# Transformer forward pass: differential attention, two gated FFNs, delta-rule mixer

A Trainium2 kernel in Tile, and a series of changes to it. Each change is traced through the code, then its result is given.

The kernel runs an attention layer, an FFN, a mixer with pooling and delta-rule branches, and a second FFN over 512 tokens of width 1024, held as four 128-token tiles. TensorE runs in program order under `tc.manual_schedule`, and most products are done by `mm3` as three matmuls on high and low parts made by `split`. Python tasks queued with `later` interleave the evictions, norms and transposes with the matmuls. Working tiles share one tag of 61 SBUF slots, most weights pass through the `raw`, `whi` and `wlo` tags of pool `wp`, and matmul results use eight PSUM banks. Dependencies tracked per tile order the engines, and `pin` holds chosen instructions to their program order.

## The inputs

The reference program's inputs, by name, type and shape:

~~~text
x: float32 [1, 512, 1024]
l0_norm_g: float32 [1024]
l0_w_in: float32 [1024, 8192]
l0_q_norm_g: float32 [64]
l0_k_norm_g: float32 [64]
l0_lam_q1: float32 [64]
l0_lam_k1: float32 [64]
l0_lam_q2: float32 [64]
l0_lam_k2: float32 [64]
l0_head_norm_g: float32 [128]
l0_w_out: float32 [2048, 1024]
l1_norm_g: float32 [1024]
l1_w_in: float32 [1024, 4096]
l1_lam_re: float32 [128, 64]
l1_lam_im: float32 [128, 64]
l1_log_dt: float32 [128]
l1_b_re: float32 [128, 64, 16]
l1_b_im: float32 [128, 64, 16]
l1_c_re: float32 [128, 16, 64]
l1_c_im: float32 [128, 16, 64]
l1_d: float32 [2048]
l1_w_glu: float32 [2048, 2048]
l1_b_glu: float32 [2048]
l1_w_out: float32 [2048, 1024]
c_2: float32 [1, 1024]
ada_w_2: float32 [1, 1024, 9216]
ada_b_2: float32 [1, 9216]
norm_g_2: float32 [1, 3, 1024]
ffn1_w_in_2: float32 [1, 1024, 5632]
ffn1_w_out_2: float32 [1, 2816, 1024]
ffn2_w_in_2: float32 [1, 1024, 5632]
ffn2_w_out_2: float32 [1, 2816, 1024]
mix_w_in_2: float32 [1, 1024, 6672]
conv_w_2: float32 [1, 4, 3072]
a_log_2: float32 [1, 8]
dt_bias_2: float32 [1, 8]
dn_norm_g_2: float32 [1, 128]
pool_w_2: float32 [1, 4, 128, 128]
pool_scale_2: float32 [1, 512]
pool_proj_2: float32 [1, 512, 1024]
dn_proj_2: float32 [1, 1024, 1024]
mix_w_out_2: float32 [1, 1024, 1024]
final_g_2: float32 [1024]
~~~

## The kernel

This version passes the check below. Parts that the changes do not touch are left out, as marked.

~~~python
import math
import heapq
from contextlib import ExitStack
import concourse.bass as bass
import concourse.tile as tile
from concourse import mybir
from concourse._compat import with_exitstack
F32 = mybir.dt.float32
F32R = mybir.dt.float32r
AF = mybir.ActivationFunctionType
ALU = mybir.AluOpType
AX = mybir.AxisListType
P = 128
S = 512
NT = S // P
D = 1024
KD = D // P
EPS = 1e-6
NEG = -3.0e38
DA_HEADS = 16
BRANCH = 2048
LAM0 = 0.8 - 0.6
SLOPES = [2.0 ** (-8.0 * (i + 1) / DA_HEADS) for i in range(DA_HEADS)]
FFN = 2816
KF = FFN // P
SLOTS = 61
PRIO = 200
DL = dict(ada=21.24, qk=11.18, p0=10.0, wt=6.0, o=14.0, U=10.0, hn=7.73, lev=3.5, ch=2.2, cs=25.33, po=13.74, pr=18.0, T=3.17, la=6, gs=4, gp=5, Ts=6.12, P2=150)
ORDER = ["M1", "M4", "M7", "M6", "M5", "M2", "M3"]
TOTAL = [80, 77, 80, 43]
EXTRA = [4, 0, 0, 0, 0, 1, 0, 1]
class Net:
    def __init__(self, ctx, tc, a):
        self.tc, self.nc, self.a = tc, tc.nc, a
        nc = self.nc
        pool = lambda name, bufs=1, **k: ctx.enter_context(tc.tile_pool(name=name, bufs=bufs, **k))
        self.const = pool("const")
        self.hp = pool("hp")
        self.wp = pool("wp", 4)
        self.wk = pool("wk", SLOTS)
        self.sp = pool("sp", 4)
        self.dram = pool("dram", 1, space=bass.MemoryType.DRAM)
        self.ps = pool("ps", 1, space=bass.MemoryType.PSUM)
        self.now, self.seq, self.tasks = 0.0, 0, []
        self.mod, self.ada_queue, self.ada_busy, self.scratch = {}, [], False, None
        self.ident = self.const.tile([P, P], F32, name="ident")
        self.mhalf = self.const.tile([P, 8], F32, name="mhalf")
        nc.vector.memset(self.mhalf, -0.5)
        self.x = [None] * NT
    def later(self, delay, fn):
        heapq.heappush(self.tasks, (self.now + delay, self.seq, fn))
        self.seq += 1
    def spend(self, us):
        self.now += us
        while self.tasks and self.tasks[0][0] <= self.now:
            heapq.heappop(self.tasks)[2]()
    def run_until(self, cond):
        while not cond():
            due, _, fn = heapq.heappop(self.tasks)
            self.now = max(self.now, due)
            fn()
    def mm(self, out, a, b, start=True, stop=True, onto=False):
        self.nc.tensor.matmul(out, a, b, start=start, stop=stop, skip_group_check=onto)
        n = math.prod(b.shape[1:])
        self.now += 0.00167 * n if b.dtype == F32 else max(0.107, 0.00042 * n)
    def mm3(self, out, a, b, first, last, onto=False):
        self.mm(out, a[0], b[0], first, False, onto)
        self.mm(out, a[0], b[1], False, False, onto)
        self.mm(out, a[1], b[0], False, last, onto)
    def transpose4(self, out, src):
        for j in range(4):
            self.nc.tensor.transpose(out[:, j * P:(j + 1) * P], src(j), self.ident)
            self.now += 0.11
    def bank(self, name):
        return self.ps.tile([P, 512], F32, tag="b", name=name, bufs=8)
    def tile(self, name, dt=F32):
        return self.wk.tile([P, 512], dt, tag="w", name=name)
    def split(self, hi, lo, src):
        return (self.nc.scalar.copy(hi, src),
                self.nc.vector.tensor_tensor(lo, src, hi.bitcast(F32), op=ALU.subtract))
    def raw_w(self, src, kk, nn):
        raw = self.wp.tile([P, kk, nn], F32, tag="raw", name="raw", bufs=3)
        self.nc.sync.dma_start(raw, src.rearrange("(k p) n -> p k n", p=P))
        return raw
    def load_w(self, src, kk, nn):
        return self.split_w(self.raw_w(src, kk, nn))
    def split_w(self, raw):
        _, kk, nn = raw.shape
        hi = self.wp.tile([P, kk, nn], F32R, tag="whi", name="whi")
        lo = self.wp.tile([P, kk, nn], F32R, tag="wlo", name="wlo")
        self.split(hi, lo, raw)
        return hi, lo
    def bcast(self, dst, row, eng=None):
        (eng or self.nc.gpsimd).dma_start(dst, row.unsqueeze(0).broadcast_to([P, row.shape[0]]))
    def load_x(self, t):
        self.x[t] = [self.tile("x") for _ in range(2)]
        for i in range(2):
            self.nc.sync.dma_start(self.x[t][i], self.a["x"][0, t * P:(t + 1) * P, i * 512:i * 512 + 512])
    def pin(self, *ins):
        for i in ins:
            self.tc.keep_in_program_order(i)
    def gemm_tok(self, act, kt, w, evict, tail=0, before=None):
        banks = {}
        ng = kt // 2
# ... lines 105 to 144 left out
    def gemm_col(self, w, kt, mov, evict):
        hi, lo = self.load_w(w, kt, P)
        b = self.bank("acc")
        for k in range(kt):
            self.mm3(b, (hi[:, k, :], lo[:, k, :]), mov(k), k == 0, k == kt - 1)
            self.spend(0)
        evict(b)
# ... lines 152 to 162 left out
    MOVING = dict(M1="B11", M2="B21", M3="B22", M4="T4", M5="T1", M6="T2", M7="T3")
    PLACE = dict(M1=(0, 0), M2=(0, 0), M6=(1, 0), M7=(1, 1), M4=(2, 0), M5=(2, 1), M3=(2, 1))
    def quarter(self, src):
        if self.half is None:
            self.half = [self.wp.tile([P, 8, P], F32R, tag=n, name=n) for n in ("whi", "wlo")]
            hi, lo = (x[:, 0:4] for x in self.half)
        else:
            hi, lo = (x[:, 4:8] for x in self.half)
            self.half = None
        self.split(hi, lo, src)
        return hi, lo
    def fast_load(self, w):
        nc = self.nc
        raw = [self.wp.tile([P, 4, 256], F32, tag="raw", name="raw", bufs=3) for _ in range(2)]
# ... lines 177 to 179 left out
        S1, S2, S3, S4 = (self.tile(f"S{i + 1}").rearrange("p (k n) -> p k n", k=4) for i in range(4))
# ... lines 181 to 186 left out
    def fast_feat(self, jobs, near=None):
# ... lines 188 to 192 left out
        def load(i):
            st.append(dict(w=self.fast_load(jobs[i][0]), banks={}, n=set()))
# ... lines 195 to 206 left out
        def ends(i, m):
            d, bk = st[i], st[i]["banks"]
            add = lambda o, x, y: nc.vector.tensor_tensor(o, x, y, op=ALU.add)
            if m == "M1":
                d["u"], d["d0"], d["d1"] = self.tile("u"), self.tile("d0"), self.tile("d1")
# ... lines 212 to 232 left out
    def hact(self, k, t):
        return tuple(h[:, k, t * P:(t + 1) * P] for h in self.hT)
    def hmov(self, k):
        return self.hT[0][:, k, :], self.hT[1][:, k, :]
    def rstd(self, ssq, n, count, pin=lambda i: None):
        nc = self.nc
        ms = self.sp.tile([P, 8], F32, tag="ms", name="ms")
        pin(nc.vector.tensor_scalar(ms[:, :n], ssq, 1.0 / count, EPS, op0=ALU.mult, op1=ALU.add))
        r = self.sp.tile([P, 8], F32, tag="rs", name="rs")
        pin(nc.gpsimd.tensor_tensor(r[:, :n], ms[:, :n], self.mhalf[:, :n], op=ALU.pow))
        return r[:, :n]
    def norm_start(self, gain, shift, quads=False):
        self.scratch = None
        self.hT = [self.hp.tile([P, KD, S], F32R, tag=f"hT{i}", name=f"hT{i}") for i in range(2)]
        self.gain, self.shift, self.ready = gain, shift, 0
        if not quads:
            return self.norm_tile
        self.parts, self.rows_, self.quads, self.extra, self.late = {}, {}, {}, {}, []
        self.inside = dict(B11=(0, 0), B21=(4, 0), B12=(0, 256), B22=(4, 256), T1=(0, 256))
        for q, (k0, c) in self.inside.items():
            self.quads[q] = lambda k, k0=k0, c=c: tuple(h[:, k0 + k, c:c + 256] for h in self.hT)
        for q in ("T3", "T2", "T4"):
            x = [[self.tile(q, F32R).rearrange("p (k n) -> p k n", k=2) for _ in range(2)] for _ in range(2)]
            self.extra[q] = x
            self.quads[q] = lambda k, x=x: tuple(h[k // 2][:, k % 2, :] for h in x)
        return self.quad_tile
    def norm_reset(self):
        self.ssq = [self.sp.tile([P, 2], F32, tag="ssq", name="ssq") for _ in range(NT)]
    def norm_half(self, t, half):
        self.nc.scalar.activation(self.tile("tmp"), self.x[t][half], AF.Square,
                                  accum_out=self.ssq[t][:, half:half + 1])
    def norm_rstd(self, t):
        s = self.ssq[t]
        self.nc.vector.tensor_tensor(s[:, 0:1], s[:, 0:1], s[:, 1:2], op=ALU.add)
        return self.rstd(s[:, 0:1], 1, D)
    def norm_rows(self, t, r, half):
        nc = self.nc
        h = self.tile("hn")
        nc.vector.scalar_tensor_tensor(h, self.x[t][half], r, self.gain[half], op0=ALU.mult, op1=ALU.mult)
        if self.shift is not None:
            (nc.gpsimd if half else nc.vector).tensor_tensor(h, h, self.shift[half], op=ALU.add)
        return h
    def norm_tile(self, t, delay=None):
        delay = DL["hn"] if delay is None else delay
        r = self.norm_rstd(t)
        for half in range(2):
            h = self.norm_rows(t, r, half)
            def go(half=half, h=h):
                b = self.bank("sc")
                self.transpose4(b, lambda j: h[:, j * P:(j + 1) * P])
                ks = slice(4 * half, 4 * half + 4)
                ts_ = slice(t * P, (t + 1) * P)
                with self.tc.high_priority(offset=PRIO):
                    self.split(self.hT[0][:, ks, ts_], self.hT[1][:, ks, ts_], b.rearrange("p (k n) -> p k n", k=4))
                self.ready += half
            self.later(delay + 1.3 * half, go)
    def quad_tile(self, t):
# ... lines 290 to 292 left out
        def go(q, h, t):
            b = self.bank("sc")
            self.transpose4(b, lambda j: h[:, j * P:(j + 1) * P])
            c = slice(t % 2 * P, t % 2 * P + P)
# ... lines 297 to 311 left out
        else:
            p0, p1 = self.rows_[t - 2]
            T = {q: self.tile(q) for q in ("T1", "T2", "T3", "T4")}
            def sums():
                sub = lambda o, x, y, e=nc.vector: e.tensor_tensor(T[o], x, y, op=ALU.subtract)
                sub("T3", h1, h0, nc.gpsimd)
                sub("T1", h0, p0)
                sub("T2", h1, T["T1"])
                sub("T4", p1, T["T2"])
# ... lines 321 to 325 left out
    def gated_add(self, gate, squares, then=None):
        nc = self.nc
        def evict(half, t, bank):
            if half and then:
                with self.tc.high_priority(offset=PRIO):
                    finish(half, t, bank)
                    then(t)
            else:
                finish(half, t, bank)
        def finish(half, t, bank):
            if gate is None:
                nc.vector.tensor_tensor(self.x[t][half], bank, self.x[t][half], op=ALU.add)
            else:
                tmp = self.tile("tmp")
# ... lines 340 to 342 left out
                self.norm_half(t, half)
        return evict
    def ada_init(self):
        nc = self.nc
        self.silu_c = self.const.tile([P, KD], F32, name="silu_c")
        e = self.sp.tile([P, KD], F32, tag="ms", name="ec")
        nc.scalar.activation(e, self.cols[:, 3:11], AF.Exp, scale=-1.0)
        nc.vector.tensor_scalar(e, e, 1.0, None, op0=ALU.add)
        nc.vector.reciprocal(e, e)
        nc.vector.tensor_tensor(self.silu_c, self.cols[:, 3:11], e, op=ALU.mult)
        self.ones = self.const.tile([P, P], F32R, name="ones")
        nc.vector.tensor_scalar(self.ones, self.ident, 0.0, 1.0, op0=ALU.mult, op1=ALU.add)
    def ada(self, s, kind, step, scratch=False):
        nc, a = self.nc, self.a
        dst = self.mod[s, kind] = [None, None]
        if scratch:
            if self.scratch is None:
                self.scratch = [self.hp.tile([P, KD, S], dt, tag=f"hT{i}", name=f"ada{i}") for i, dt in ((0, F32), (1, F32R))]
                self.turn = {}
            sc = self.scratch
        def tile_(name, dt=F32, places=None):
            if not scratch:
                return self.tile(name, dt)
            n = self.turn[name] = self.turn.get(name, -1) + 1
            return sc[0 if dt == F32 else 1][:, places[n % len(places)], :]
        def one(k, half, acc):
            c0 = s * 3 * D + kind * D + half * 512
            raw = tile_("araw", places=(0, 1, 6, 7))
            (nc.gpsimd if scratch else nc.sync).dma_start(raw, a["ada_w_2"][0, k * P:(k + 1) * P, c0:c0 + 512])
            if k == 0:
                acc = tile_("aacc", places=(2, 3))
                nc.vector.tensor_scalar(acc, raw, self.silu_c[:, 0:1], None, op0=ALU.mult)
            else:
                nc.vector.scalar_tensor_tensor(acc, raw, self.silu_c[:, k:k + 1], acc, op0=ALU.mult, op1=ALU.add)
            if k < KD - 1:
                self.later(step, lambda: one(k + 1, half, acc))
                return
            ab = self.tile("ab")
            self.bcast(ab, a["ada_b_2"][0, c0:c0 + 512])
            gb = None
            if kind == 1:
                gb = tile_("gb", places=(4, 5))
                self.bcast(gb, a["norm_g_2"][0, s, half * 512:half * 512 + 512])
            hi, lo = tile_("ahi", F32R, (0, 1)), tile_("alo", F32R, (2, 3))
            self.split(hi, lo, acc)
            self.later(DL["ada"], lambda: go(half, hi, lo, ab, gb))
            if half == 0:
                self.later(step, lambda: one(0, 1, None))
            else:
                self.ada_busy = False
                self.later(step, self.ada_next)
        def go(half, hi, lo, ab, gb):
            b = self.bank("sc")
            self.mm(b, self.ones, hi, True, False)
            self.mm(b, self.ones, lo, False, True)
            nc.vector.tensor_tensor(ab, b, ab, op=ALU.add)
            if kind == 1:
                nc.vector.scalar_tensor_tensor(ab, ab, 1.0, gb, op0=ALU.add, op1=ALU.mult)
            if kind == 2 and s != 1:
                nc.vector.tensor_scalar(ab, ab, 0.5, None, op0=ALU.mult)
            dst[half] = ab
        self.ada_queue.append(lambda: one(0, 0, None))
        self.ada_next()
    def ada_next(self):
        if self.ada_queue and not self.ada_busy:
            self.ada_busy = True
            self.ada_queue.pop(0)()
    def ada_wait(self, *need):
        self.run_until(lambda: all(self.mod[n][1] is not None for n in need))
    def start(self, w):
        nc, pin = self.nc, self.pin
        row = [self.tile("grow") for _ in range(2)]
        one = self.tile("one")
        self.cols, self.rows = (self.const.tile([P, n], F32, name=name) for name, n in (("cols", 192), ("rows", 272)))
        pin(nc.vector.memset(one[:, :P], 1.0))
        for i in range(2):
            pin(nc.gpsimd.memset(row[i], 0.0))
        raws = [[self.tile("raw") for _ in range(2)] for _ in range(NT)]
        def load(g):
            for j in range(2):
                nc.sync.dma_start(raws[g][j], w[(2 * g + j) * P:(2 * g + j + 1) * P, 0:512])
        for i in range(2):
            nc.sync.dma_start(row[i][0:1, :], self.a["l0_norm_g"][i * 512:i * 512 + 512].unsqueeze(0))
        for t in range(NT):
            self.load_x(t)
            if t == 0:
                nc.sync.dma_start(self.ident, self.a["k_ident"])
                nc.sync.dma_start(self.cols, self.a["p_cols"])
            if t == 1:
                self.bcast(self.rows, self.a["p_rows"][0], nc.sync)
            load(t)
        self.norm_reset()
        self.norm_start(None, None)
        gain = [self.bank("sc") for _ in range(2)]
        for i in range(2):
            self.mm(gain[i], one[:, :P], row[i])
        wts, banks, rows = [], {}, {}
        def squares(t):
            for half in range(2):
                pin(nc.scalar.activation(self.tile("tmp"), self.x[t][half], AF.Square,
                                         accum_out=self.ssq[t][:, half:half + 1]))
        def normed(t):
            s = self.ssq[t]
            pin(nc.vector.tensor_tensor(s[:, 0:1], s[:, 0:1], s[:, 1:2], op=ALU.add))
            r = self.rstd(s[:, 0:1], 1, D, pin)
            rows[t] = [self.tile("hn") for _ in range(2)]
            for half in range(2):
                pin(nc.vector.scalar_tensor_tensor(rows[t][half], self.x[t][half], r, gain[half], op0=ALU.mult, op1=ALU.mult))
        def weights(g):
            hi = self.wp.tile([P, 2, 512], F32R, tag="whi", name="whi")
            lo = self.wp.tile([P, 2, 512], F32R, tag="wlo", name="wlo")
            for j in range(2):
                pin(nc.scalar.copy(hi[:, j, :], raws[g][j]))
            wts.append((hi, lo))
        def lows(g):
            for j in range(2):
                hi, lo = (x[:, j, :] for x in wts[g])
                pin(nc.vector.tensor_tensor(lo, raws[g][j], hi.bitcast(F32), op=ALU.subtract))
        def turned(t):
            for half in range(2):
                b = self.bank("sc")
                self.transpose4(b, lambda j: rows[t][half][:, j * P:(j + 1) * P])
                ks, ts_ = slice(4 * half, 4 * half + 4), slice(t * P, (t + 1) * P)
                pin(*self.split(self.hT[0][:, ks, ts_], self.hT[1][:, ks, ts_], b.rearrange("p (k n) -> p k n", k=4)))
            self.ready += 1
        def product(t, g):
            if t not in banks:
                banks[t] = self.bank("acc")
            for j in range(2):
                k = 2 * g + j
                self.mm3(banks[t], self.hact(k, t), (wts[g][0][:, j, :], wts[g][1][:, j, :]), k == 0, k == KD - 1)
# ... lines 474 to 506 left out
    def attention_layer(self):
        nc, a, sp = self.nc, self.a, self.sp
        small = lambda name, n=1: self.const.tile([P, n], F32, name=name)
        w = a["l0_w_in"]
        self.start(w)
        d3 = self.tile("d3")
        nc.gpsimd.dma_start(d3, a["k_d3"])
        cols, rows = self.cols, self.rows
        gq, gk, hg = (cols[:, i:i + 1] for i in range(3))
        lam = [rows[:, 64 * i:64 * i + 64] for i in range(4)]
        nc.vector.scalar_tensor_tensor(gq, gq, -0.125, gk, op0=ALU.mult, op1=ALU.mult)
        nc.vector.tensor_scalar(hg, hg, 1.0 - LAM0, None, op0=ALU.mult)
        ls, nlam = small("ls", 2), small("nlam")
        for i in range(2):
            nc.vector.tensor_tensor_reduce(lam[2 * i], lam[2 * i], lam[2 * i + 1], scale=1.0, scalar=0.0,
                                           op0=ALU.mult, op1=ALU.add, accum_out=ls[:, i:i + 1])
        nc.scalar.activation(ls, ls, AF.Exp)
        nc.vector.tensor_tensor(nlam, ls[:, 1:2], ls[:, 0:1], op=ALU.subtract)
        nc.vector.tensor_scalar(nlam, nlam, -LAM0, None, op0=ALU.add)
        q_, k_, v_, z_, o_, og_, av_ = {}, {}, {}, {}, {}, {}, {}
        done = dict(attn=-1, og=0)
        def qk(g, which):
            lo_, hi_ = slice(0, 64), slice(64, P)
            own, other = (lo_, hi_), (hi_, lo_)
            tiles = lambda name: [[self.tile(name, F32R) for _ in range(4)] for _ in range(2)]
            dst = tiles("qkT")
            if which == 0:
                los = [self.tile("qkl", F32R) for _ in range(4)]
                q_[g] = dst
            else:
                los = tiles("qkl")
                k_[g] = dst, los
            raws = {}
            def across(out, src):
                nc.sync.dma_start(out.bitcast(F32), src.bitcast(F32))
            def evict(t, bank):
                raw = self.tile("qraw")
                nc.scalar.copy(raw, bank)
                sq = self.tile("sq")
                nc.scalar.activation(sq, raw, AF.Square)
                ss = sp.tile([P, 8], F32, tag="ss8", name="ss8")
                nc.vector.tensor_reduce(ss, sq.rearrange("p (h d) -> p h d", d=64), axis=AX.X, op=ALU.add)
                r = self.rstd(ss, 8, 64)
                r3 = raw.rearrange("p (h d) -> p h d", d=64)
                nc.gpsimd.tensor_tensor(r3, r3, r.unsqueeze(2).broadcast_to([P, 8, 64]), op=ALU.mult)
                if which == 0:
                    self.later(DL["qk"] + 1.5 * t, lambda: query(t, raw))
                    return
                raws[t] = raw
                if t == NT - 1:
                    for h in range(4):
                        self.later(DL["qk"] + 1.5 * h, lambda h=h: key(h))
            def query(t, raw):
                b = self.bank("tr")
                self.transpose4(b, lambda h: raw[:, h * P:(h + 1) * P])
                for m in range(2):
                    o = own[m]
                    nc.scalar.activation(dst[m][t][o], b[o], AF.Copy, scale=gq[o])
                for m in range(2):
                    o = own[m]
                    nc.vector.scalar_tensor_tensor(los[t][o], b[o], gq[o], dst[m][t][o].bitcast(F32), op0=ALU.mult,
                                                   op1=ALU.subtract)
                    across(dst[m][t][other[m]], los[t][o])
            def key(h):
                b = self.bank("tr")
                self.transpose4(b, lambda t: raws[t][:, h * P:(h + 1) * P])
                for m in range(2):
                    o = own[m]
                    nc.scalar.copy(dst[m][h][o], b[o])
                    across(dst[m][h][other[m]], dst[m][h][o])
                for m in range(2):
                    o = own[m]
                    nc.vector.tensor_tensor(los[m][h][o], b[o], dst[m][h][o].bitcast(F32), op=ALU.subtract)
                    across(los[m][h][other[m]], los[m][h][o])
            c0 = which * BRANCH + g * 512
# ... lines 582 to 586 left out
        def vg(g):
            v_[g] = [self.tile("v") for _ in range(NT)]
            self.gemm_tok(self.hact, KD, w[:, 2 * BRANCH + g * 512:2 * BRANCH + g * 512 + 512],
                          lambda t, bank: nc.scalar.copy(v_[g][t], bank))
        def zg(g):
            z = [self.tile("z") for _ in range(4)]
# ... lines 593 to 601 left out
        def attn(g, total):
            step = [total / 4 * f for f in (0.13, 0.20, 0.29, 0.38)]
            def head(h):
                bias = self.tile("bias")
                nc.scalar.mul(bias, d3, -SLOPES[h])
                st = sp.tile([P, 2, NT], F32, tag="st", name="st")
                rs = sp.tile([P, 2, NT], F32, tag="rsum", name="rsum")
                unit(h, 0, bias, st, rs)
            def unit(h, b, bias, st, rs):
                L = P * (b + 1)
                qs, (kh, kl) = q_[g], k_[g]
                hs = slice(h % 4 * P, h % 4 * P + P)
                W = max(L, 256)
                mn = sp.tile([P, 2], F32, tag="mx", name="mn")
                p_ = []
                for m in range(2):
# ... lines 618 to 620 left out
                    pt = self.tile(f"p{m}")
# ... lines 622 to 628 left out
                co = sp.tile([P, 1], F32, tag="co", name="co")
# ... lines 630 to 636 left out
            def trans(h, b, p0, rs):
                tr = self.bank("tr")
                for c in range(b + 1):
                    nc.tensor.transpose(tr[:, c * P:(c + 1) * P], p0[:, c * P:(c + 1) * P], self.ident)
                    self.now += 0.11
                wt = self.tile("wt")
                nc.scalar.copy(wt[:, :P * (b + 1)], tr[:, :P * (b + 1)])
                self.later(DL["wt"], lambda: weigh(h, b, wt, rs))
            def weigh(h, b, wt, rs):
# ... lines 646 to 652 left out
                o = self.tile("o")
# ... lines 654 to 656 left out
                sq = self.tile("sq")
                nc.scalar.activation(sq, o, AF.Square)
                ss = sp.tile([P, NT], F32, tag="ss4", name="ss4")
# ... lines 660 to 668 left out
        def og(h):
            tr = self.bank("tr")
            self.transpose4(tr, lambda b: o_[h][:, b * P:(b + 1) * P])
            f = self.tile("ogf")
            nc.vector.scalar_tensor_tensor(f, tr, hg, z_[h // 4][h % 4], op0=ALU.mult, op1=ALU.mult)
            og_[h] = (self.tile("oghi", F32R), self.tile("oglo", F32R))
            self.split(*og_[h], f)
            done["og"] += 1
# ... lines 677 to 686 left out
        def attn_done(g):
            self.run_until(lambda: done["attn"] >= g)
# ... lines 689 to 721 left out
    def ffn(self, s, win, wout, nxt):
        nc = self.nc
        sg, gT, gs = {}, {}, {}
        def gate(i):
            def done(bank, d0, d1):
                for o, d in ((d0[:, :256], bank), (d1, d1), (d0[:, 256:], d0[:, 256:])):
                    nc.scalar.activation(o, d, AF.Silu)
                sg[i] = d0, d1
            return done
        def up(i):
            def done(bank, *d):
                c = slice(0, 256), slice(256, 512)
                nc.vector.tensor_tensor(d[0][:, c[0]], bank, sg[i][0][:, c[0]], op=ALU.mult)
                nc.gpsimd.tensor_tensor(d[1], d[1], sg[i][1], op=ALU.mult)
                nc.gpsimd.tensor_tensor(d[0][:, c[1]], d[0][:, c[1]], sg[i][0][:, c[1]], op=ALU.mult)
                for n in range(2):
                    gT[2 * i + n] = d[n]
            return done
# ... lines 740 to 743 left out
        first = [self.tile("d0") for _ in range(2)]
        sg[0] = first
        def ev_up(n, bank):
            gT[n] = sg[0][n]
            nc.vector.tensor_tensor(gT[n], bank, gT[n], op=ALU.mult)
# ... lines 749 to 751 left out
        def split_g(k):
            if k not in gs:
                gs[k] = self.tile("gs", F32R), self.tile("gs", F32R)
                self.split(*gs[k], gT[k])
        def act(k, t):
            split_g(k)
            return tuple(g[:, t * P:(t + 1) * P] for g in gs[k])
# ... lines 759 to 769 left out
    def lazily(self, make):
        fn = []
        def call(t):
            if not fn:
                fn.append(make())
            fn[0](t)
        return call
    def next_norm(self, s):
        self.ada_wait((s, 0), (s, 1))
        return self.norm_start(self.mod[s, 1], self.mod[s, 0], s != 1)
    def mixer(self):
        nc, a, sp = self.nc, self.a, self.sp
        H = 8
        win = a["mix_w_in_2"][0]
        C = self.const
# ... lines 785 to 787 left out
        small = lambda name, n=NT: sp.tile([P, n], F32, tag=f"sm{n}", name=name, bufs=24 if n == NT else 4)
        cst = self.tile("cst")
# ... lines 790 to 796 left out
        Q_ = [self.tile(f"Q{i}") for i in range(3)]
        for q in Q_:
            nc.gpsimd.memset(q, 0.0)
        G = lambda name: C.tile([P, H, NT], F32, name=name)
        beta, gc, egc = G("beta"), G("gc"), G("egc")
        gdram = self.dram.tile([H, S], F32, name="gdram")
        fl = lambda x: x.rearrange("p h t -> p (h t)")
        st = {"gates": False, "qkv": -1, "delta": -1, "og": 0}
        def ev_ba(bank):
            ba = self.tile("ba")
            nc.scalar.copy(ba[:16], bank[:16, :])
            self.later(1.5, lambda: ba_trans(ba))
        def ba_trans(ba):
# ... lines 810 to 814 left out
            work = self.tile("gwork")
# ... lines 816 to 838 left out
            def cumsum():
                cs = self.bank("sc")
                self.mm(cs[:, :32], tri, fl(y))
                nc.vector.tensor_copy(fl(gc), cs[:, :32])
                nc.scalar.activation(egc, gc, AF.Exp)
                self.later(1.0, rows)
            def rows():
                tr2 = self.bank("sc")
                nc.tensor.transpose(tr2[:32, :P], fl(gc), self.ident)
                gt = self.tile("gt")
                nc.vector.tensor_copy(gt[:32, :P], tr2[:32, :P])
                nc.gpsimd.dma_start(gdram.rearrange("h (t n) -> (h t) n", n=P), gt[:32, :P])
                st["gates"] = True
            self.later(DL["cs"], cumsum)
        conv_out = {}
        def ev_conv(n):
            def ev(bank):
                r = self.tile("cvr")
                nc.scalar.copy(r, bank)
                y = self.tile("cvy")
# ... lines 859 to 865 left out
        def conv(n):
            self.gemm_col(win[:, 512 + n * P:512 + (n + 1) * P], KD, self.hmov, ev_conv(n))
        def mm4(out, a_, b_, t0=0, cols=lambda x: x):
            for t in range(t0, NT):
                self.mm(cols(out[:, sl(t)]), a_[:, sl(t)], cols(b_[:, sl(t)]))
        def delta(h):
            yq, yk, yv = conv_out[h], conv_out[8 + h], conv_out[16 + h]
            d = {}
            def decays():
                row = self.tile("row")
                self.bcast(row, gdram[h], nc.gpsimd)
                E, ET, er = self.tile("E"), self.tile("ET"), self.tile("er")
                nc.vector.tensor_tensor(ch(E), ch(row), bc4(gc[:, h, :]), op=ALU.subtract)
                ekd = small("ekd")
                nc.vector.tensor_tensor(ekd, ch(row)[:, :, P - 1], gc[:, h, :], op=ALU.subtract)
                nc.gpsimd.affine_select(ch(ET), ch(E), [[0, NT], [1, P]], ALU.is_ge, NEG, base=0, channel_multiplier=-1)
                nc.gpsimd.affine_select(ch(E), ch(E), [[0, NT], [-1, P]], ALU.is_gt, -NEG, base=0, channel_multiplier=1)
                egl = small("egl")
                d.update(E=E, ET=ET, qd=er, egl=egl, ekd=ekd)
                self.later(4.0, lambda: exps(row, E, ET, er, egl, ekd))
            def exps(row, E, ET, er, egl, ekd):
                nc.scalar.activation(er, row, AF.Exp)
                nc.scalar.activation(egl, ch(row)[:, :, P - 1], AF.Exp)
                nc.scalar.activation(ekd, ekd, AF.Exp)
                nc.scalar.activation(ET, ET, AF.Exp)
                nc.scalar.activation(E, E, AF.Exp, scale=-1.0)
                nc.vector.tensor_tensor(er, yq, er, op=ALU.mult)
            def products():
                ssq = small("ssqk", 2 * NT)
                trk = self.bank("sc")
                self.transpose4(trk, lambda t: yk[:, sl(t)])
                kt = self.tile("kt")
                nc.scalar.copy(kt, trk)
                sq = self.tile("sq")
                nc.scalar.activation(sq, trk, AF.Square)
                nc.vector.tensor_reduce(ssq[:, NT:], ch(sq), axis=AX.X, op=ALU.add)
                trq = self.bank("sc")
                self.transpose4(trq, lambda t: yq[:, sl(t)])
                sq = self.tile("sq")
                nc.scalar.activation(sq, trq, AF.Square)
                nc.vector.tensor_reduce(ssq[:, 0:NT], ch(sq), axis=AX.X, op=ALU.add)
                nc.vector.tensor_scalar(ssq, ssq, EPS, None, op0=ALU.add)
                r = small("rqk", 2 * NT)
                nc.gpsimd.tensor_tensor(r, ssq, self.mhalf, op=ALU.pow)
                rq, rk = r[:, :NT], r[:, NT:]
                bv, b2, bB = small("bv"), small("b2"), small("bB")
                nc.gpsimd.tensor_tensor(bv, beta[:, h, :], rk, op=ALU.mult)
                nc.gpsimd.tensor_tensor(b2, bv, rk, op=ALU.mult)
                nc.gpsimd.tensor_tensor(bB, b2, egc[:, h, :], op=ALU.mult)
                rqs = small("rqs")
                nc.gpsimd.tensor_scalar(rqs, rq, P ** -0.5, None, op0=ALU.mult)
                d.update(kt=kt, bv=bv, b2=b2, bB=bB, rqs=rqs)
                self.later(2.0, products2)
            def products2():
                E, ET, b2, kt = d["E"], d["ET"], d["b2"], d["kt"]
                kk = self.bank("sc")
                mm4(kk, yk, yk)
                for t in range(NT):
                    nc.vector.scalar_tensor_tensor(E[:, sl(t)], kk[:, sl(t)], b2[:, t:t + 1], E[:, sl(t)], op0=ALU.mult, op1=ALU.mult)
                substitution()
                qk = self.bank("sc")
                mm4(qk, yk, yq)
                nc.vector.tensor_tensor(ET, qk, ET, op=ALU.mult)
                kd = self.tile("kd")
# ... lines 930 to 933 left out
            def values():
                trv = self.bank("sc")
                self.transpose4(trv, lambda t: yv[:, sl(t)])
                vb = self.tile("vb")
                for t in range(NT):
                    nc.scalar.activation(vb[:, sl(t)], trv[:, sl(t)], AF.Copy, scale=d["bv"][:, t:t + 1])
                d["vb"] = vb
            def substitution():
                A = d["E"]
                tmp = self.tile("abd")
                nc.vector.tensor_tensor(ch(tmp), ch(A), bmask.unsqueeze(1).broadcast_to([P, NT, P]), op=ALU.mult)
                Ac = sp.tile([P, NT, 16], F32, tag="Ac", name="Ac", bufs=1)
                nc.vector.tensor_reduce(Ac, tmp.rearrange("p (t b j) -> p t j b", t=NT, b=8), axis=AX.X, op=ALU.add)
                La = [self.tile("La").rearrange("p (i t j) -> p i t j", i=8, t=NT) for _ in range(2)]
                xs = sp.tile([P, NT, 16], F32, tag="xs", name="xs", bufs=1)
                pr = sp.tile([P, NT, 16], F32, tag="pr", name="pr", bufs=1)
                nc.vector.tensor_copy(xs, delta0.unsqueeze(1).broadcast_to([P, NT, 16]))
                def shuffles(i0):
                    for i in range(max(i0, 1), i0 + 4):
                        nc.vector.stream_shuffle(La[i // 8][:, i % 8], Ac, [i] * 16 + [16 + i] * 16)
                    self.later(0.7, (lambda: shuffles(i0 + 4)) if i0 < 12 else (lambda: solve(0)))
                def solve(j0):
                    for j in range(j0, min(j0 + 3, 15)):
                        for i0, i1, L in ((j + 1, 8, La[0]), (max(j + 1, 8), 16, La[1])):
                            if i0 < i1:
                                o8 = i0 // 8 * 8
                                nc.vector.tensor_tensor(pr[:, :, i0:i1], L[:, i0 - o8:i1 - o8, :, j].rearrange("p i t -> p t i"),
                                                        xs[:, :, j:j + 1].broadcast_to([P, NT, i1 - i0]), op=ALU.mult)
                        nc.vector.tensor_tensor(xs[:, :, j + 1:], xs[:, :, j + 1:], pr[:, :, j + 1:], op=ALU.subtract)
                    self.later(0.7, (lambda: solve(j0 + 3)) if j0 < 12 else expand)
                def expand():
                    U = self.tile("U")
                    b8 = lambda x, n: x.unsqueeze(n).broadcast_to([P, NT, 8, 16])
                    nc.vector.tensor_tensor(U.rearrange("p (t b i) -> p t b i", t=NT, b=8), b8(xs, 2),
                                            b8(bmask.rearrange("p (b i) -> p b i", b=8), 1), op=ALU.mult)
                    d["U"] = U
                    self.later(DL["U"], lambda: inverse(0))
                self.later(2.0, lambda: shuffles(0))
            def inverse(lev):
                s = 16 << lev
                odd = lambda x: x.rearrange("p (u two s) -> p u two s", two=2, s=s)[:, :, 1, :]
                A, U, Q = d["E"], d["U"], Q_[lev]
                qp = self.bank("sc")
                mm4(qp, A, U, cols=odd)
                na = 4 // (1 << lev)
                msk = mq[lev].rearrange("p (a s) -> p a s", s=s).unsqueeze(1).broadcast_to([P, NT, na, s])
                v4 = lambda x: x.rearrange("p (t a two s) -> p t a two s", t=NT, two=2, s=s)[:, :, :, 1, :]
                nc.vector.tensor_tensor(v4(Q), v4(qp), msk, op=ALU.mult)
                xp = self.bank("sc")
                self.transpose4(xp, lambda t: U[:, sl(t)])
                X = self.tile("X")
                nc.scalar.copy(X, xp)
                def second():
                    up = self.bank("sc")
                    mm4(up, X, Q, cols=odd)
                    nc.vector.tensor_tensor(odd(U), odd(U), odd(up), op=ALU.subtract)
                    self.later(DL["lev"], (lambda: inverse(lev + 1)) if lev < 2 else weights)
                self.later(DL["lev"], second)
            def weights():
                wp_ = self.bank("sc")
                mm4(wp_, d["kt"], d["U"], 1)
                wT = self.tile("wT")
                nc.scalar.mul(wT[:, P:], wp_[:, P:], -1.0)
                d["wT"] = wT
                d["ob"] = self.bank("acc")
                self.later(DL["lev"], lambda: chunk(0, None))
            def chunk(t, S_):
                vp = self.bank("tr")
                self.mm(vp[:, :P], d["U"][:, sl(t)], d["vb"][:, sl(t)], True, t == 0)
                if t:
                    self.mm(vp[:, :P], d["wT"][:, sl(t)], S_, False, True)
                vn = sp.tile([P, P], F32, tag="vn", name="vn", bufs=2)
                nc.scalar.copy(vn, vp[:, :P])
                self.later(DL["ch"], lambda: chunk2(t, S_, vn))
            def chunk2(t, S_, vn):
                ob = d["ob"]
                if t:
                    self.mm(ob[:, sl(t)], d["qd"][:, sl(t)], S_, True, False)
                self.mm(ob[:, sl(t)], d["ET"][:, sl(t)], vn, t == 0, True)
                if t < NT - 1:
                    up = self.bank("av")
                    self.mm(up[:, :P], d["kd"][:, sl(t)], vn)
                    nS = sp.tile([P, P], F32, tag="S", name="S", bufs=2)
                    if t:
# ... lines 1018 to 1023 left out
            def finish():
                o = self.tile("o")
                nc.scalar.copy(o, d["ob"])
                sq = self.tile("sq")
                nc.scalar.activation(sq, o, AF.Square)
                so, rs = small("so"), d["rqs"]
                nc.vector.tensor_reduce(so, ch(sq), axis=AX.X, op=ALU.add)
                nc.vector.tensor_tensor(so, so, rs, op=ALU.mult)
# ... lines 1032 to 1037 left out
            def gate(o):
                tr = self.bank("sc")
                self.transpose4(tr, lambda t: o[:, sl(t)])
                nc.vector.scalar_tensor_tensor(og_[h], tr, dng, og_[h], op0=ALU.mult, op1=ALU.mult)
                st["og"] += 1
# ... lines 1043 to 1045 left out
        def zcol(h):
            og_[h] = self.tile("z")
            self.gemm_col(win[:, 3584 + h * P:3584 + (h + 1) * P], KD, self.hmov,
                          lambda bank: nc.scalar.activation(og_[h], bank, AF.Silu))
        yT, m1 = {}, {}
        def pool_branch(g):
            W = 16
            s0 = self.tile("xp")
            self.gemm_col(win[:, g * P:(g + 1) * P], KD, self.hmov, lambda bank: nc.scalar.copy(s0, bank))
            cur = s0
            for i in range(g + 1):
                nx = self.tile("xw")
# ... lines 1058 to 1061 left out
            po = self.tile("po")
# ... lines 1063 to 1066 left out
            pw = self.tile("pw")[:, :P]
            nc.gpsimd.dma_start(pw, a["pool_w_2"][0, g])
            def go():
                b = self.bank("av")
                self.mm(b, pw, po)
                nc.vector.tensor_scalar(po, b, psc[:, g:g + 1], None, op0=ALU.mult)
                yT[g] = (self.tile("yT", F32R), self.tile("yT", F32R))
                self.split(*yT[g], po)
            self.later(DL["po"], go)
        def gcol(n):
            m1[n] = self.tile("m1")
            self.gemm_col(win[:, 4624 + n * P:4624 + (n + 1) * P], KD, self.hmov,
                          lambda bank: nc.scalar.activation(m1[n], bank, AF.Sigmoid))
        def yacol(n):
            self.gemm_col(a["pool_proj_2"][0, :, n * P:(n + 1) * P], 4, lambda k: yT[k],
                          lambda bank: nc.vector.tensor_tensor(m1[n], bank, m1[n], op=ALU.mult))
# ... lines 1083 to 1087 left out
        def scol(n):
            sg[n] = self.tile("sg")
            c0 = 5648 + n * P
            self.gemm_col(win[:, c0:c0 + P], KD, self.hmov, lambda bank: nc.scalar.activation(sg[n], bank, AF.Sigmoid))
# ... lines 1092 to 1114 left out
        oT = [self.hp.tile([P, KD, S], F32R, tag=f"hT{i}", name=f"oT{i}") for i in range(2)]
# ... lines 1116 to 1118 left out
        for n in range(KD):
            def ev(bank):
                nc.vector.tensor_tensor(sg[n], bank, sg[n], op=ALU.mult)
                nc.vector.tensor_tensor(sg[n], sg[n], m1[n], op=ALU.add)
                mT[n] = (self.tile("mT", F32R), self.tile("mT", F32R))
                self.split(*mT[n], sg[n])
# ... lines 1125 to 1132 left out
    def final(self, out):
        nc = self.nc
        gain = [self.tile("gain") for _ in range(2)]
# ... lines 1136 to 1138 left out
        def store(t):
            r = self.norm_rstd(t)
            for half in range(2):
                h = self.norm_rows(t, r, half)
                nc.sync.dma_start(out[0, t * P:(t + 1) * P, half * 512:half * 512 + 512], h)
        return store
@with_exitstack
def tile_kernel(ctx, tc, out, **a):
    net = Net(ctx, tc, a)
    with tc.manual_schedule(engines={tc.nc.tensor.engine}):
        net.attention_layer()
        net.ffn(0, a["ffn1_w_in_2"][0], a["ffn1_w_out_2"][0], lambda: net.next_norm(1))
        net.mixer()
        net.ffn(2, a["ffn2_w_in_2"][0], a["ffn2_w_out_2"][0], lambda: net.final(out))
_INS = [
# ... lines 1154 to 1156 left out
_ROWS = ["l0_lam_q1", "l0_lam_k1", "l0_lam_q2", "l0_lam_k2", "a_log_2", "dt_bias_2"]
_SMALL = _ROWS + ["l0_q_norm_g", "l0_k_norm_g", "l0_head_norm_g", "c_2", "conv_w_2", "dn_norm_g_2", "pool_scale_2"]
# ... lines 1159 to 1163 left out
    def pairs(s):
        m = (p // s % 2 == 0) & (f // s == p // s + 1)
        return m.reshape(P, -1, 2, s)[:, :, 1, :].reshape(P, 64)
# ... lines 1167 to 1172 left out
def packed(inputs):
# ... lines 1174 to 1177 left out
    cols = [
        np.tile(g["l0_q_norm_g"], 2)[:, None], np.tile(g["l0_k_norm_g"], 2)[:, None], g["l0_head_norm_g"][:, None],
# ... lines 1180 to 1185 left out
def kernel(**inputs):
# ... lines 1187 to 1194 left out
    for n, v in data.items():
        arrays[f"in_{n}_dram"] = v
        aps[n] = nc.dram_tensor(f"in_{n}_dram", v.shape, mybir.dt.from_np(v.dtype), kind="ExternalInput").ap()
    out = nc.dram_tensor("out_0_dram", (1, S, D), F32, kind="ExternalOutput").ap()
# ... lines 1199 to 1203 left out
~~~

## The check

Each version is built for the chip and then run in the instruction-level simulator with its race detector on. The run must end, and the outputs must be finite and agree with the reference within bounds. A version can fail by a data race (a PSUM bank conflict among them), a semaphore race, a deadlock, NaN or inf, wrong values, a read of memory that it has not written, or a refusal by the build. The simulator fills memory that was never written with NaN and refuses most reads of bytes that still belong to an earlier tile. Tile gives a tile its slot at its first write; tiles of one tag take their slots in the order in which the code first writes them, while other ready work may be reordered; a deadlock over slots is found when the kernel is built.

## Change 1, to the kernel above

~~~diff
--- before.py
+++ after.py
@@ -947,7 +947,7 @@
                 La = [self.tile("La").rearrange("p (i t j) -> p i t j", i=8, t=NT) for _ in range(2)]
                 xs = sp.tile([P, NT, 16], F32, tag="xs", name="xs", bufs=1)
                 pr = sp.tile([P, NT, 16], F32, tag="pr", name="pr", bufs=1)
-                nc.vector.tensor_copy(xs, delta0.unsqueeze(1).broadcast_to([P, NT, 16]))
+                self.pin(nc.vector.tensor_copy(xs, delta0.unsqueeze(1).broadcast_to([P, NT, 16])))
                 def shuffles(i0):
                     for i in range(max(i0, 1), i0 + 4):
                         nc.vector.stream_shuffle(La[i // 8][:, i % 8], Ac, [i] * 16 + [16 + i] * 16)
~~~

The copy of `delta0` into `xs` in `substitution` is now passed to `self.pin`, so it keeps its place in program order. Two things are to be checked: whether the single `xs` slot is freed by the previous head's `expand` through work that can all run ahead of the pinned copy, and whether every `solve` step reads `xs` only after that copy has filled it.

The tag `xs` has `bufs=1`, so one head's copy needs the slot that the head before it holds. The instructions on that earlier tile are its own copy, the products and subtractions in `solve`, and the product in `expand`. All are on `nc.vector`; apart from the copy none is pinned, and none of them reads a tile of the next head. While a pinned copy waits for its slot, the `solve` steps and the `expand` that free it can therefore be taken ahead of it. The copies already follow one another by the order of the tag, and the vector step in front of the copy, the `tensor_reduce` into `Ac`, uses no `xs`, so the pin closes no circle.

The copy writes [P, 4, 16], all 64 elements of each partition. `solve` takes j from 0 to 14 and reads `xs[:, :, j:j + 1]` and `xs[:, :, j + 1:]` of that same tile. The Trainium skill's page on VectorE says that the DRAIN alone does not make a same-engine read after write safe; the builder tracks this dependency and adds the wait. Pinning the writer takes none of these waits away.

Verdict: it passes the check.

Result: the version passed the check.

## Change 2, to the kernel above

~~~diff
--- before.py
+++ after.py
@@ -91,11 +91,11 @@
         self.split(hi, lo, raw)
         return hi, lo
     def bcast(self, dst, row, eng=None):
-        (eng or self.nc.gpsimd).dma_start(dst, row.unsqueeze(0).broadcast_to([P, row.shape[0]]))
+        return (eng or self.nc.gpsimd).dma_start(dst, row.unsqueeze(0).broadcast_to([P, row.shape[0]]))
     def load_x(self, t):
         self.x[t] = [self.tile("x") for _ in range(2)]
-        for i in range(2):
-            self.nc.sync.dma_start(self.x[t][i], self.a["x"][0, t * P:(t + 1) * P, i * 512:i * 512 + 512])
+        return [self.nc.sync.dma_start(self.x[t][i], self.a["x"][0, t * P:(t + 1) * P, i * 512:i * 512 + 512])
+                for i in range(2)]
     def pin(self, *ins):
         for i in ins:
             self.tc.keep_in_program_order(i)
@@ -411,31 +411,29 @@
         self.run_until(lambda: all(self.mod[n][1] is not None for n in need))
     def start(self, w):
         nc, pin = self.nc, self.pin
+        gain = [self.tile("gain") for _ in range(2)]
         row = [self.tile("grow") for _ in range(2)]
         one = self.tile("one")
-        self.cols, self.rows = (self.const.tile([P, n], F32, name=name) for name, n in (("cols", 192), ("rows", 272)))
         pin(nc.vector.memset(one[:, :P], 1.0))
         for i in range(2):
             pin(nc.gpsimd.memset(row[i], 0.0))
         raws = [[self.tile("raw") for _ in range(2)] for _ in range(NT)]
         def load(g):
             for j in range(2):
-                nc.sync.dma_start(raws[g][j], w[(2 * g + j) * P:(2 * g + j + 1) * P, 0:512])
+                pin(nc.sync.dma_start(raws[g][j], w[(2 * g + j) * P:(2 * g + j + 1) * P, 0:512]))
         for i in range(2):
-            nc.sync.dma_start(row[i][0:1, :], self.a["l0_norm_g"][i * 512:i * 512 + 512].unsqueeze(0))
+            pin(nc.sync.dma_start(row[i][0:1, :], self.a["l0_norm_g"][i * 512:i * 512 + 512].unsqueeze(0)))
         for t in range(NT):
-            self.load_x(t)
+            pin(*self.load_x(t))
             if t == 0:
-                nc.sync.dma_start(self.ident, self.a["k_ident"])
-                nc.sync.dma_start(self.cols, self.a["p_cols"])
-            if t == 1:
-                self.bcast(self.rows, self.a["p_rows"][0], nc.sync)
+                pin(nc.sync.dma_start(self.ident, self.a["k_ident"]))
             load(t)
         self.norm_reset()
-        self.norm_start(None, None)
-        gain = [self.bank("sc") for _ in range(2)]
+        self.norm_start(gain, None)
         for i in range(2):
-            self.mm(gain[i], one[:, :P], row[i])
+            b = self.bank("sc")
+            self.mm(b, one[:, :P], row[i])
+            gain[i] = b
         wts, banks, rows = [], {}, {}
         def squares(t):
             for half in range(2):
@@ -511,7 +509,10 @@
         self.start(w)
         d3 = self.tile("d3")
         nc.gpsimd.dma_start(d3, a["k_d3"])
-        cols, rows = self.cols, self.rows
+        cols, rows = small("cols", 192), small("rows", 272)
+        nc.sync.dma_start(cols, a["p_cols"])
+        self.bcast(rows, a["p_rows"][0], nc.sync)
+        self.cols, self.rows = cols, rows
         gq, gk, hg = (cols[:, i:i + 1] for i in range(3))
         lam = [rows[:, 64 * i:64 * i + 64] for i in range(4)]
         nc.vector.scalar_tensor_tensor(gq, gq, -0.125, gk, op0=ALU.mult, op1=ALU.mult)
~~~

The change pins the loads in `start`, adds two `gain` tiles whose list entries are later replaced by banks, and moves the `cols` and `rows` tiles and loads into `attention_layer`. Two things are to be checked: whether everything that reads `self.cols` or `self.rows` runs after `attention_layer` sets and loads them, and whether the two SBUF `gain` tiles are neither read nor given a `wk` slot.

`self.cols, self.rows = cols, rows` follows both loads, and the `gq` and `lam` work stands below it. `gain[i] = b` replaces both SBUF entries before `normed` uses `gain[half]`; unwritten tiles get no slot. Both places hold.

The first pinned load, into `row[i][0:1, :]`, waits for `pin(nc.gpsimd.memset(row[i], 0.0))`. Program order keeps the pinned loads of `ident` and `raws` behind those of `x`. The loads in `raw_w` are unpinned, use the same `nc.sync` and read only DRAM, so they go first. Three fill the `bufs=3` slots of `raw` in `wp`; the fourth waits.

A `raw` slot is freed by `split`, which writes `whi`. Tiles of `whi` are first written in code order, and those of `weights(g)` come first. They are copied from `raws`, whose pinned loads stand behind those of `x`. If the pinned loads of `x` cannot go, no `raw` slot is freed. A holder of the single `xs` slot, whose last reader is `expand` far downstream, cannot free it either.

Verdict: it deadlocks.

Result: the version deadlocked.

~~~text
DeadlockException: Deadlock detected!
Tile xs_11044 (needed by I-11046, InstTensorCopy from kernel.py::951) is waiting for a slot of tag 'xs' (without tag= or offset=, a tile's tag is its name) of pool 'sp' (bufs=1); all of that tag's slots are held by xs_10779.
Tile raw_470 (needed by I-471, InstDMACopy from kernel.py::83) is waiting for a slot of tag 'raw' (without tag= or offset=, a tile's tag is its name) of pool 'wp' (bufs=3); all of that tag's slots are held by raw_452, raw_458, raw_464.
If the tiles on a line above must be live at the same time, raise bufs= for their tag or give some of them another tag.
  line 1200, in kernel: with tile.TileContext(nc) as tc:
~~~

## Change 3, to the kernel above

~~~diff
--- before.py
+++ after.py
@@ -42,7 +42,7 @@
         self.dram = pool("dram", 1, space=bass.MemoryType.DRAM)
         self.ps = pool("ps", 1, space=bass.MemoryType.PSUM)
         self.now, self.seq, self.tasks = 0.0, 0, []
-        self.mod, self.ada_queue, self.ada_busy, self.scratch = {}, [], False, None
+        self.mod, self.ada_queue, self.ada_busy, self.scratch, self.early = {}, [], False, None, []
         self.ident = self.const.tile([P, P], F32, name="ident")
         self.mhalf = self.const.tile([P, 8], F32, name="mhalf")
         nc.vector.memset(self.mhalf, -0.5)
@@ -413,7 +413,6 @@
         nc, pin = self.nc, self.pin
         row = [self.tile("grow") for _ in range(2)]
         one = self.tile("one")
-        self.cols, self.rows = (self.const.tile([P, n], F32, name=name) for name, n in (("cols", 192), ("rows", 272)))
         pin(nc.vector.memset(one[:, :P], 1.0))
         for i in range(2):
             pin(nc.gpsimd.memset(row[i], 0.0))
@@ -427,9 +426,6 @@
             self.load_x(t)
             if t == 0:
                 nc.sync.dma_start(self.ident, self.a["k_ident"])
-                nc.sync.dma_start(self.cols, self.a["p_cols"])
-            if t == 1:
-                self.bcast(self.rows, self.a["p_rows"][0], nc.sync)
             load(t)
         self.norm_reset()
         self.norm_start(None, None)
@@ -511,7 +507,10 @@
         self.start(w)
         d3 = self.tile("d3")
         nc.gpsimd.dma_start(d3, a["k_d3"])
-        cols, rows = self.cols, self.rows
+        cols, rows = small("cols", 192), small("rows", 272)
+        nc.sync.dma_start(cols, a["p_cols"])
+        self.bcast(rows, a["p_rows"][0], nc.sync)
+        self.cols, self.rows = cols, rows
         gq, gk, hg = (cols[:, i:i + 1] for i in range(3))
         lam = [rows[:, 64 * i:64 * i + 64] for i in range(4)]
         nc.vector.scalar_tensor_tensor(gq, gq, -0.125, gk, op0=ALU.mult, op1=ALU.mult)
~~~

The change moves the creation and loading of `cols` and `rows` from `start` to `attention_layer`, after `self.start(w)`, and adds an empty list `self.early`. Two things are to be checked: whether nothing that runs inside `start` needs `self.cols` or `self.rows`, and whether the moved loads can complete before their first readers without waiting on work queued behind those readers.

The steps printed in `start` use neither. `squares` reads `self.x[t]`; `normed` reads `self.ssq`, `self.x` and the two `gain` banks; `weights` and `lows` read `raws`; `turned` reads `self.ident`; `product` reads `hT` and `wts`. The `rows` that `normed` fills is the local dictionary of `wts, banks, rows = [], {}, {}`, a different object from `self.rows`. Of the lines printed, `gq` and `lam` in `attention_layer`, below the new loads, want the parameters first.

`cols` and `rows` are tiles of pool `const`, each the one tile of its name, so no older tile holds their slot. Both loads are on `nc.sync` and read kernel inputs in DRAM, so no compute engine has to produce anything for them, and neither is pinned behind another load. They fill all 192 and all 272 columns. Both stand ahead of the first `scalar_tensor_tensor` on `gq`, so each reader is recorded as depending on a load and waits for its completion. `self.cols, self.rows = cols, rows` then hands the same loaded tiles to `ada_init`.

Verdict: it passes the check.

Result: the version passed the check.

## Change 4, on top of change 3

~~~diff
--- before.py
+++ after.py
@@ -42,7 +42,7 @@
         self.dram = pool("dram", 1, space=bass.MemoryType.DRAM)
         self.ps = pool("ps", 1, space=bass.MemoryType.PSUM)
         self.now, self.seq, self.tasks = 0.0, 0, []
-        self.mod, self.ada_queue, self.ada_busy, self.scratch, self.early = {}, [], False, None, []
+        self.mod, self.ada_queue, self.ada_busy, self.scratch = {}, [], False, None
         self.ident = self.const.tile([P, P], F32, name="ident")
         self.mhalf = self.const.tile([P, 8], F32, name="mhalf")
         nc.vector.memset(self.mhalf, -0.5)
@@ -91,11 +91,11 @@
         self.split(hi, lo, raw)
         return hi, lo
     def bcast(self, dst, row, eng=None):
-        (eng or self.nc.gpsimd).dma_start(dst, row.unsqueeze(0).broadcast_to([P, row.shape[0]]))
+        return (eng or self.nc.gpsimd).dma_start(dst, row.unsqueeze(0).broadcast_to([P, row.shape[0]]))
     def load_x(self, t):
         self.x[t] = [self.tile("x") for _ in range(2)]
-        for i in range(2):
-            self.nc.sync.dma_start(self.x[t][i], self.a["x"][0, t * P:(t + 1) * P, i * 512:i * 512 + 512])
+        return [self.nc.sync.dma_start(self.x[t][i], self.a["x"][0, t * P:(t + 1) * P, i * 512:i * 512 + 512])
+                for i in range(2)]
     def pin(self, *ins):
         for i in ins:
             self.tc.keep_in_program_order(i)
@@ -411,6 +411,7 @@
         self.run_until(lambda: all(self.mod[n][1] is not None for n in need))
     def start(self, w):
         nc, pin = self.nc, self.pin
+        gain = [self.tile("gain") for _ in range(2)]
         row = [self.tile("grow") for _ in range(2)]
         one = self.tile("one")
         pin(nc.vector.memset(one[:, :P], 1.0))
@@ -508,8 +509,8 @@
         d3 = self.tile("d3")
         nc.gpsimd.dma_start(d3, a["k_d3"])
         cols, rows = small("cols", 192), small("rows", 272)
-        nc.sync.dma_start(cols, a["p_cols"])
-        self.bcast(rows, a["p_rows"][0], nc.sync)
+        self.pin(nc.sync.dma_start(cols, a["p_cols"]))
+        self.pin(self.bcast(rows, a["p_rows"][0], nc.sync))
         self.cols, self.rows = cols, rows
         gq, gk, hg = (cols[:, i:i + 1] for i in range(3))
         lam = [rows[:, 64 * i:64 * i + 64] for i in range(4)]
~~~

The change removes `self.early`, makes `bcast` and `load_x` return their DMAs, creates two further `gain` tiles in `start`, and pins the `cols` and `rows` loads. Two things are to be checked: whether the pinned loads can issue at their place on the sync queue without waiting on later work, and whether the added `gain` tiles, rebound before use, take no `wk` slot.

The two pinned loads, `self.pin(nc.sync.dma_start(cols, a["p_cols"]))` and `self.pin(self.bcast(rows, a["p_rows"][0], nc.sync))`, read kernel inputs in DRAM. They write `const` tiles for the first time, so neither waits for a slot, a memset or a compute engine. The printed loads of `row`, `x`, `ident` and `raws` in `start` carry no pin, so `cols` is ready when its turn comes, `rows` follows it, and the `gq` and `lam` readers wait for them. `bcast` now returns its DMA, so `pin` receives an instruction. `load_x` issues the same two DMAs from a list comprehension, and `start` drops the list.

`gain = [self.tile("gain") for _ in range(2)]` makes two tiles that nothing has written when `gain = [self.bank("sc") for _ in range(2)]` rebinds the name. `self.mm(gain[i], one[:, :P], row[i])` then writes the banks, and `normed`, a closure over the same local, reads the banks. A slot comes with the first write, so the SBUF pair takes none of the 61.

Verdict: it passes the check.

Result: the version passed the check.

## Change 5, to the kernel above

~~~diff
--- before.py
+++ after.py
@@ -351,7 +351,7 @@
         nc.vector.reciprocal(e, e)
         nc.vector.tensor_tensor(self.silu_c, self.cols[:, 3:11], e, op=ALU.mult)
         self.ones = self.const.tile([P, P], F32R, name="ones")
-        nc.vector.tensor_scalar(self.ones, self.ident, 0.0, 1.0, op0=ALU.mult, op1=ALU.add)
+        self.pin(nc.vector.tensor_scalar(self.ones, self.ident, 0.0, 1.0, op0=ALU.mult, op1=ALU.add))
     def ada(self, s, kind, step, scratch=False):
         nc, a = self.nc, self.a
         dst = self.mod[s, kind] = [None, None]
~~~

The write of `ones` from `ident` in `ada_init` is now passed to `self.pin`, so it keeps its place in program order. Two things are to be checked: whether the load of `ident` can complete without any work held behind the pinned write, and whether `ones` is fully written before the matmuls in `go` of `ada` read it.

`nc.sync.dma_start(self.ident, self.a["k_ident"])` stands in `start` at `t == 0` and is not pinned. It reads a kernel input in DRAM and fills a `const` tile of its own name, so it waits for neither a slot nor a compute engine. The pinned `tensor_scalar` on `nc.vector` has `ident` as its one tensor input, and `ones` is another `const` tile with no older holder. The pinned vector steps printed in `start` work on `one`, `x`, `raws`, `gain` and what is made from them, none of it made from `ones`. The load therefore completes with no need of anything behind the write.

The write covers [P, P] and forms `ident` times 0.0 plus 1.0, so all 128 by 128 elements become 1.0 from a fully loaded tile. In `go`, the matmuls with `hi` and with `lo` read that whole tile on TensorE. The builder records both as reads after the vector write and makes them wait for its completion; the pin leaves that dependency as it was.

Verdict: it passes the check.

Result: the version passed the check.
